# Retention and Fourier mixing layers with modulation and routed experts

A Trainium2 kernel in raw Bass, and a series of changes to it. Each change is traced through the code, then its result is given.

In `phase_heads` each engine, apart from prologues before the loop and closing waits after it, runs its work inside `Fori(0, HEADS)`, four heads. Sync streams weight and modulation chunks through the four slots of `raw`, ScalarE and VectorE split the weight chunks into high and low parts, and TensorE adds three products per pair into the `pj` banks. Each head also makes five modulation rows: VectorE accumulates `macc` starting from `mbias`, TensorE sums it over partitions with `ones`, VectorE copies the sum into the single row `mout`, and gpsimd stores that row to `scr["mod"]`. Order between engines is written by hand with semaphores, whose thresholds inside the loops grow with `h`. `alloc` registers `clear()`, which resets the phase's semaphores when the phase's stack closes.

## The inputs

The reference program's inputs, by name, type and shape:

~~~text
x: float32 [1, 512, 1024]
c: float32 [1, 1024]
ctx: float32 [1, 256, 1024]
c_ctx: float32 [1024]
w_mod: float32 [2, 1024, 6144]
b_mod: float32 [2, 6144]
norm_mix: float32 [2, 1024]
norm_ffn: float32 [2, 1024]
norm_final: float32 [1024]
ret_w_in: float32 [1, 1024, 6144]
ret_decay: float32 [1, 2, 4]
ret_gn: float32 [1, 2048]
ret_w_out: float32 [1, 2048, 1024]
fn_w_out: float32 [1, 1024, 1024]
na_w_qkv: float32 [0, 1024, 3072]
na_rpb: float32 [0, 16, 15, 31]
na_w_out: float32 [0, 1024, 1024]
router_w: float32 [1024, 16]
router_bias: float32 [16]
moe_w_gate: float32 [2, 16, 1024, 1024]
moe_w_up: float32 [2, 16, 1024, 1024]
moe_w_down: float32 [2, 16, 1024, 1024]
~~~

## The kernel

This version passes the check below. Parts that the changes do not touch are left out, as marked.

~~~python
import concourse.bass as bass
from concourse import mybir
from contextlib import ExitStack
F32, F32R = mybir.dt.float32, mybir.dt.float32r
I32, U32 = mybir.dt.int32, mybir.dt.uint32
ALU = mybir.AluOpType
ACT = mybir.ActivationFunctionType
AX = mybir.AxisListType
P = 128
D = 1024
KT = D // P
SEQ, CTX = 512, 256
NX, NC = SEQ // P, CTX // P
NTOK = NX + NC
NMOD = 6
EPS = 1e-6
HEADS, DK, DV = 4, 256, 512
NE, NG, EPG = 16, 4, 4
MAX_OVER = (2 * SEQ) // (P + 1)
NBLK = NE + MAX_OVER
XR = SEQ + 3 * P
XO = SEQ - P
CR = SEQ + P
STRIPS = XR + CR
H = 512
FG = 256
BIG = 1e30
class Count:
    def __init__(self, sem, base=0):
        self.sem, self.n, self.base = sem, 0, base
# ... lines 31 to 34 left out
    def after(self, eng):
        eng.wait_ge(self.sem, self.base + self.n)
def alloc(nc, ctx, tag):
    def sb(name, shape, dt=F32):
        return ctx.enter_context(nc.sbuf_tensor(f"{tag}_{name}", shape, dt))
    sems = []
    def clear():
        nc.clear_and_free_semaphores(sems)
        nc.all_engine_barrier()
    ctx.callback(clear)
    def sem(name):
        sems.append(nc.alloc_semaphore(f"{tag}_{name}"))
        return sems[-1]
    def banks(name, n):
        return [ctx.enter_context(nc.psum_tensor(f"{tag}_{name}{i}", [P, H], F32)) for i in range(n)]
    return sb, sem, banks
def f(ap):
    return ap.bitcast(F32)
def phase_first(nc, a, scr, ident, minus_half, cT, hTh, hTl):
    SL = 2 * D // H
    NCH = 2 * SL
    EW = 2 * XR + 2 * CR
    with ExitStack() as ctx:
# ... lines 58 to 60 left out
        brow = sb("brow", [2, 2 * D])
        dist, dl = sb("dist", [P, EW]), sb("dl", [P, 2 * HEADS])
        t = sb("t", [P, 8, 2 * HEADS])
        ex, strip = sb("ex", [P, EW]), sb("strip", [P, STRIPS])
        xt = sb("xt", [P, NTOK, D])
# ... lines 66 to 78 left out
        with nc.Block() as block:
            @block.sync
            def _(sp):
                sp.dma_start(crow[0:KT, :], a["c"].rearrange("o (k p) -> (o k) p", p=P)).then_inc(s_c, 16)
                sp.dma_start(crow[KT:2 * KT, :], a["c_ctx"].rearrange("(k p) -> k p", p=P)).then_inc(s_c, 16)
                sp.dma_start(ident[:], a["identity"]).then_inc(s_id, 16)
                for c in range(NCH):
                    if c >= 4:
                        sp.wait_ge(chunk_used, c - 3)
                    sp.dma_start(wm[:, c % 4], w_view[c % 2, :, :, (c // 2) * H:(c // 2 + 1) * H]).then_inc(w_in[c], 16)
                sp.wait_ge(row_ready, SL)
                sp.dma_start(scr["mod"][0, :, 0:2 * D], brow[:]).then_inc(mod_out, 16)
                sp.wait_ge(mod_out, 16)
                for s in range(2):
                    for v in (1, 0):
                        sp.dma_start(md[:, 2 * s + v, :],
                                     scr["mod"][0, s:s + 1, v * D:(v + 1) * D].to_broadcast([P, D])).then_inc(md_in, 16)
# ... lines 96 to 122 left out
            def _(act):
# ... lines 124 to 144 left out
                def exps(h):
                    if h:
                        act.wait_ge(strip_ready, h)
                    fwd, bwd = t[:, 7, h:h + 1], t[:, 7, HEADS + h:HEADS + h + 1]
                    act.activation(ex[:, 0:XR], dist[:, 0:XR], ACT.Exp, scale=fwd)
                    act.activation(ex[:, XR:2 * XR], dist[:, XR:2 * XR], ACT.Exp, scale=bwd)
                    act.activation(ex[:, 2 * XR:2 * XR + CR], dist[:, 2 * XR:2 * XR + CR], ACT.Exp, scale=fwd)
                    act.activation(ex[:, 2 * XR + CR:], dist[:, 2 * XR + CR:], ACT.Exp, scale=bwd).then_inc(e_ready, 1)
                for h in range(HEADS):
                    exps(h)
                for tb in range(NTOK):
# ... lines 156 to 161 left out
            def _(pool):
                pool.dma_start(dl[:], a["ret_decay"].rearrange("o a h -> o (a h)").to_broadcast([P, 2 * HEADS])
                               ).then_inc(s_dl, 16)
                pool.memset(minus_half[:], -0.5).then_inc(half_ok, 1)
                pool.wait_ge(half_ok, 1)
                pool.wait_ge(ms, 1)
                pool.tensor_tensor(rs[:], ss[:], minus_half[:, 0:NTOK], ALU.pow).then_inc(rs_ready, 1)
                for h in range(HEADS):
                    pool.wait_ge(strip_ready, h + 1)
                    pool.dma_start(scr["strips"][h], strip[:]).then_inc(strip_out, 16)
                    pool.wait_ge(strip_out, 16 * h + 16)
# ... lines 173 to 232 left out
                        n = 2 * tb + half
                        dve.wait_ge(hi, n + 1)
                        dst = slice(4 * half, 4 * half + 4)
                        dve.tensor_tensor(hTl[:, dst, tb * P:(tb + 1) * P],
                                          pT[n % 4][:, :].rearrange("p (k c) -> p k c", k=4),
                                          f(hTh[:, dst, tb * P:(tb + 1) * P]), ALU.subtract).then_inc(lo, 1)
def three(pe, out, lhs, rhs, start, stop):
    pe.matmul(out, lhs[0], rhs[0], start=start, stop=False)
    pe.matmul(out, lhs[0], rhs[1], start=False, stop=False)
    return pe.matmul(out, lhs[1], rhs[0], start=False, stop=stop)
def phase_heads(nc, a, scr, ident, minus_half, cT, hTh, hTl):
    CPS = 4
    NCH = 3 * CPS
    NSL = 2 * NTOK + NX
    MH = 5
    ITEMS = []
    for c in range(CPS, NCH + CPS):
        ITEMS.append(("w", c, 0))
        if c < CPS + MH:
            ITEMS += [("m", c - CPS, q) for q in range(4)]
    NIT = len(ITEMS)
    RING = 4
    assert NIT % RING == 0 and CPS == RING
    at_item = {it: r for r, it in enumerate(ITEMS)}
    arrivals, seen = {}, [2] * RING
    for r, it in enumerate(ITEMS):
        seen[r % RING] += 2 if it[0] == "w" and it[1] >= NCH else 1
        arrivals[it] = seen[r % RING]
    per_turn = [n - 2 for n in seen]
    with ExitStack() as ctx:
        sb, sem, banks = alloc(nc, ctx, "heads")
        raw = sb("raw", [P, RING, 2, H])
        wh, wl = sb("wh", [P, RING, 2, H], F32R), sb("wl", [P, RING, 2, H], F32R)
        rope = sb("rope", [P, NX, 2, 2, DK // 4])
        rt = sb("rt", [P, 2, 4, 2, 2, DK // 4])
        qk = sb("qk", [P, NX, 2, 2, 2, DK // 4])
        kc = sb("kc", [P, NC, DK])
        qh, ql = sb("qh", [P, 2, SEQ], F32R), sb("ql", [P, 2, SEQ], F32R)
        kh, kl = sb("kh", [P, 2, NTOK * P], F32R), sb("kl", [P, 2, NTOK * P], F32R)
        vh, vl = sb("vh", [P, NTOK, DV], F32R), sb("vl", [P, NTOK, DV], F32R)
        gs, gn = sb("gs", [P, NX, DV]), sb("gn", [P, DV])
        strip = sb("strip", [P, STRIPS])
        af = sb("af", [P, 2, SEQ])
        ah, al = sb("ah", [P, 2, SEQ], F32R), sb("al", [P, 2, SEQ], F32R)
        og = sb("og", [P, NX, DV])
        bst, mv, pad = sb("bst", [P, NX, 6]), sb("mv", [P, NX, 4]), sb("pad", [1, 1])
        macc, mbias, mout = sb("macc", [P, 2, H]), sb("mbias", [P, H]), sb("mout", [1, H])
        ones, zero = sb("ones", [P, 1]), sb("zero", [P, D // 8])
        pj, pS = banks("pj", NTOK), banks("pS", 2)
        raw_in = [sem(f"raw_in{i}") for i in range(RING)]
        rope_in, strip_in, gn_in, set_ok = sem("rope_in"), sem("strip_in"), sem("gn_in"), sem("constants_set")
        hi, consumed, chunk_used, proj = sem("w_hi"), sem("raw_consumed"), sem("chunk_used"), sem("projected")
        rope_read, kc_read, rotated = sem("rope_read"), sem("ctx_key_read"), sem("rotated")
        v_hi, v_lo, g_read, g_ready = sem("v_hi"), sem("v_lo"), sem("gate_read"), sem("gate_ready")
        qkt, qkt_hi, qkt_lo = sem("qk_transposed"), sem("qkT_hi"), sem("qkT_lo")
        s_done, a_f, a_hi, a_lo = sem("scores_done"), sem("att_f32"), sem("att_hi"), sem("att_lo")
        av, o_done, o_read, ms, rstd = sem("av_done"), sem("o_done"), sem("o_read"), sem("o_var"), sem("o_rstd")
        normed, gated, dv, zero_out = sem("o_normed"), sem("gated"), sem("dve_steps"), sem("zero_out")
        bias_in, m_first, m_sum, m_row, m_out = (sem(n) for n in ("mod_bias_in", "mod_first", "mod_summed", "mod_row", "mod_out"))
        row_free, pool_pad = sem("mod_row_free"), sb("pool_pad", [1, 1])
        m_acc, m_step = sem("mod_accumulated"), sem("mod_steps")
        g_out = [sem(f"gated_out{i}") for i in range(NX)]
        w1 = a["ret_w_in"].rearrange("o (k p) n -> p (o k) n", p=P)
        wm = [a["w_mod"][lay].rearrange("(k p) n -> p k n", p=P) for lay in range(2)]
        xs_rows, ys_rows = (scr[n].rearrange("(b p) (q d) -> b p q d", p=P, q=8) for n in ("xs", "ys"))
        b_mod = a["b_mod"].rearrange("(o l) n -> o (l n)", o=1)
        def mod_at(h, v):
            return (0, h * (2 * H) + (2 * D + v * H)) if v < 2 else (1, h * (3 * H) + (v - 2) * H)
        with nc.Block() as block:
            @block.sync
            def _(sp):
                def load_w(h, c, slot):
                    s, cc = c % NCH // CPS, c % CPS
                    if s == 0:
                        for part in range(2):
                            sp.dma_start(raw[:, slot, :, part * DK:(part + 1) * DK],
                                         w1[:, 2 * cc:2 * cc + 2, bass.ds(h * DK + (c // NCH) * DK + part * D, DK)]
                                         ).then_inc(raw_in[slot], 16)
                    else:
                        sp.dma_start(raw[:, slot], w1[:, 2 * cc:2 * cc + 2, bass.ds(h * DV + 2 * s * D, DV)]
                                     ).then_inc(raw_in[slot], 16)
                for c in range(CPS):
                    load_w(0, c, c)
                sp.dma_start(rope[:], a["rope"].rearrange("p t (a b c) -> p t a b c", a=2, b=2)).then_inc(rope_in, 16)
                sp.wait_ge(set_ok, 1)
                sp.dma_start(mbias[0:1, :], a["b_mod"][0:1, 2 * D:2 * D + H]).then_inc(bias_in, 16)
                with sp.Fori(0, HEADS) as h:
                    for r, it in enumerate(ITEMS):
                        sp.wait_ge(consumed, h * NIT + r + 1)
                        if it[0] == "w":
                            load_w(h, it[1], r % RING)
                        else:
                            lay, col = mod_at(h, it[1])
                            sp.dma_start(raw[:, r % RING], wm[lay][:, 2 * it[2]:2 * it[2] + 2, bass.ds(col, H)]
                                         ).then_inc(raw_in[r % RING], 16)
                            if it[2] == 2:
                                lay, col = mod_at(h, it[1] + 1) if it[1] + 1 < MH else mod_at(h + 1, 0)
                                sp.wait_ge(m_first, h * MH + it[1] + 1)
                                sp.dma_start(mbias[0:1, :], b_mod[:, bass.ds(lay * NMOD * D + col, H)]
                                             ).then_inc(bias_in, 16)
                        if it == ("w", 9, 0):
                            sp.wait_ge(g_ready, h * NX + 1)
                            sp.wait_ge(a_lo, h * NTOK + 1)
                            sp.dma_start(strip[:], scr["strips"][bass.ds(h, 1)].rearrange("o p w -> (o p) w")
                                         ).then_inc(strip_in, 16)
                            sp.dma_start(gn[:], a["ret_gn"][0:1, bass.ds(h * DV, DV)].to_broadcast([P, DV])
                                         ).then_inc(gn_in, 16)
                sp.wait_ge(bias_in, 16 * (HEADS * MH + 1))
            @block.tensor
            def _(pe):
                with pe.Fori(0, HEADS) as h:
                    def transpose_qk(t):
                        if t < NX:
                            pe.wait_ge(rotated, h * NX + t + 1)
                        else:
                            pe.wait_ge(kc_read, h * NC + t - NX + 1)
                        if t >= 2:
                            pe.wait_ge(qkt_lo, h * NTOK + t - 1)
                        for i in range(0 if t < NX else 2, 4):
                            src = (qk[:, t, i // 2, i % 2].rearrange("p b c -> p (b c)") if t < NX
                                   else kc[:, t - NX, (i - 2) * P:(i - 1) * P])
                            last = pe.transpose(pS[t % 2][:, i * P:(i + 1) * P], src, ident[:])
                        last.then_inc(qkt, 1)
                    def sum_mod(v):
                        if v >= 2:
                            pe.wait_ge(m_row, h * MH + v - 1)
                        pe.wait_ge(m_acc, h * MH + v + 1)
                        pe.matmul(pS[v % 2][0:1, :], ones[:], macc[:, v % 2], start=True, stop=True).then_inc(m_sum, 1)
                    for c in range(NCH):
                        s, cc = c // CPS, c % CPS
                        if c < CPS:
                            pe.wait_ge(consumed, h * NIT + c + 1)
                        else:
                            pe.wait_ge(consumed, h * NIT + RING + at_item["w", c, 0] + 1)
                        for t in range(NX if s == 2 else NTOK):
                            if cc == 0:
                                if s == 0 and t < NX:
                                    pe.wait_ge(o_read, h * NX + t + 1)
                                elif s == 1 and t < NX:
                                    pe.wait_ge(rope_read, h * NX + t + 1)
                                elif s == 1:
                                    pe.wait_ge(kc_read, h * NC + t - NX + 1)
                                elif s == 2:
                                    pe.wait_ge(v_lo, h * NTOK + t + 1)
                            c0 = DK if s == 0 and t >= NX else 0
                            for k in range(2):
                                kk = 2 * cc + k
                                last = three(pe, pj[t][:, c0:H],
                                             (hTh[:, kk, t * P:(t + 1) * P], hTl[:, kk, t * P:(t + 1) * P]),
                                             (wh[:, cc, k, c0:H], wl[:, cc, k, c0:H]),
                                             kk == 0, kk == KT - 1)
                            if cc == CPS - 1:
                                last.then_inc(proj, 1)
                        if cc < CPS - 1:
                            last.then_inc(chunk_used, 1)
                        if c in (2, 3, 4, 6, 7):
                            sum_mod({2: 0, 3: 1, 4: 2, 6: 3, 7: 4}[c])
                        if c == 8:
                            pe.wait_ge(m_row, h * MH + MH)
                        if 8 <= c < 11:
                            transpose_qk(2 * (c - 8))
                            transpose_qk(2 * (c - 8) + 1)
                    pe.wait_ge(qkt_lo, h * NTOK + NTOK)
                    pe.wait_ge(v_lo, h * NTOK + NTOK)
                    def scores(j):
                        for kk in range(2):
                            last = three(pe, pS[j % 2][:, :],
# ... lines 400 to 431 left out
                act.activation(wh[:, cc], raw[:, slot], ACT.Copy).then_inc(hi, 1)
            @block.scalar
            def _(act):
                for s in g_out:
                    act.nop().then_inc(s, 1)
                for c in range(CPS):
                    split_hi(act, 0, c)
                with act.Fori(0, HEADS) as h:
                    def qkT_hi(t):
                        act.wait_ge(qkt, h * NTOK + t + 1)
                        cols = slice(t * P, (t + 1) * P)
                        if t < NX:
                            act.activation(qh[:, :, cols], pS[t % 2][:, 0:2 * P].rearrange("p (i c) -> p i c", c=P),
                                           ACT.Copy)
                        act.activation(kh[:, :, cols], pS[t % 2][:, 2 * P:].rearrange("p (i c) -> p i c", c=P),
                                       ACT.Copy).then_inc(qkt_hi, 1)
                    def att_hi(j):
                        act.wait_ge(a_f, h * NTOK + j + 1)
                        if j >= 2:
                            act.wait_ge(av, h * (NTOK - 1) + j - 1)
                        act.activation(ah[:, j % 2], af[:, j % 2], ACT.Copy).then_inc(a_hi, 1)
                    for c in (4, 5, 6):
                        split_hi(act, h, c)
                    for t in range(NX, NTOK):
                        act.wait_ge(proj, h * NSL + t + 1)
                        act.activation(kc[:, t - NX], pj[t][:, DK:H], ACT.Copy).then_inc(kc_read, 1)
                    for c in (7, 8, 9, 10):
                        split_hi(act, h, c)
                    for t in range(NTOK):
                        act.wait_ge(proj, h * NSL + NTOK + t + 1)
                        act.activation(vh[:, t], pj[t][:, :], ACT.Copy).then_inc(v_hi, 1)
                    for n, c in enumerate((11, 12, 13)):
                        split_hi(act, h, c)
                        qkT_hi(2 * n)
                        qkT_hi(2 * n + 1)
                    split_hi(act, h, 14)
                    for t in range(NX):
                        act.wait_ge(proj, h * NSL + 2 * NTOK + t + 1)
                        act.activation(gs[:, t], pj[t][:, :], ACT.Silu).then_inc(g_read, 1)
                    att_hi(0)
                    split_hi(act, h, 15)
                    for j in range(1, NTOK):
                        att_hi(j)
                    for i in range(NX):
                        act.wait_ge(g_out[i], h * 16 + 1)
                        act.wait_ge(o_done, h * NX + i + 1)
                        act.activation(og[:, i], pj[i][:, :], ACT.Copy).then_inc(o_read, 1)
                    for i in range(NX):
                        act.wait_ge(gated, h * NX + i + 1)
                        act.dma_start(scr["gated"][i * P:(i + 1) * P, bass.ds(h * DV, DV)], og[:, i]
                                      ).then_inc(g_out[i], 16)
                for s in g_out:
                    act.wait_ge(s, 16 * HEADS + 1)
            @block.gpsimd
            def _(pool):
                pool.memset(ones[:], 1.0)
                pool.memset(zero[:], 0.0)
                pool.memset(mbias[:], 0.0).then_inc(set_ok, 1)
                pool.nop().then_inc(g_ready, 1)
                pool.nop().then_inc(row_free, 1)
                pool.wait_ge(set_ok, 1)
                src = zero[:].rearrange("p (q d) -> p q d", q=1).to_broadcast([P, 8, D // 8])
                for b in range(NBLK + 1):
                    pool.dma_start(xs_rows[b], src).then_inc(zero_out, 16)
                for b in range(NE + 1, NBLK + 1):
                    pool.dma_start(ys_rows[b], src).then_inc(zero_out, 16)
                with pool.Fori(0, HEADS) as h:
                    def store_mod(v):
                        pool.wait_ge(m_row, h * MH + v + 1)
                        lay, col = mod_at(h, v)
                        pool.dma_start(scr["mod"][lay, 0:1, bass.ds(col, H)], mout[:]).then_inc(m_out, 16)
                        pool.wait_ge(m_out, h * (16 * MH) + 16 * v + 16)
                        pool.tensor_tensor(pool_pad[:], ones[0:1, :], ones[0:1, :], ALU.mult).then_inc(row_free, 1)
                    store_mod(0)
                    for t in range(NX):
                        pool.wait_ge(rope_read, h * NX + t + 1)
                        m = rt[:, t % 2]
                        pool.tensor_tensor(qk[:, t, :, :, 0], m[:, 0], m[:, 1], ALU.subtract)
                        pool.tensor_tensor(qk[:, t, :, :, 1], m[:, 2], m[:, 3], ALU.add).then_inc(rotated, 1)
                    for v in range(1, MH):
                        store_mod(v)
                    pool.wait_ge(gn_in, h * 16 + 16)
                    for t in range(NX):
                        pool.wait_ge(g_read, h * NX + t + 1)
                        pool.tensor_tensor(gs[:, t], gs[:, t], gn[:], ALU.mult).then_inc(g_ready, 1)
                    for i in range(NX):
                        pool.wait_ge(ms, h * NX + i + 1)
                        pool.tensor_tensor(mv[:, i, 3:4], mv[:, i, 2:3], minus_half[:, 0:1], ALU.pow
                                           ).then_inc(rstd, 1)
                pool.wait_ge(zero_out, 16 * (NBLK + 1 + MAX_OVER))
                pool.wait_ge(m_out, 16 * HEADS * MH)
            @block.vector
            def _(dve):
                def split_lo(h, c):
                    dve.wait_ge(hi, h * NCH + c + 1)
                    slot = c if c < CPS else at_item["w", c, 0] % RING
                    dve.tensor_tensor(wl[:, c % CPS], raw[:, slot], f(wh[:, c % CPS]), ALU.subtract
                                      ).then_inc(consumed, 1)
                dve.nop().then_inc(o_read, NX)
                dve.nop().then_inc(a_lo, 1)
                for c in range(CPS):
                    split_lo(0, c)
                dve.wait_ge(rope_in, 16)
                with dve.Fori(0, HEADS) as h:
                    def weigh_mod(v):
                        dve.wait_ge(bias_in, h * (16 * MH) + 16 * v + 16)
                        steps = 0
                        for k in range(KT):
                            it = ("m", v, k // 2)
                            slot = at_item[it] % RING
                            if k % 2 == 0:
                                dve.wait_ge(raw_in[slot], h * (16 * per_turn[slot]) + 16 * arrivals[it])
                            if k == 0:
                                if v >= 2:
                                    dve.wait_ge(m_sum, h * MH + v - 1)
                            elif k == 1:
                                dve.wait_ge(m_first, h * MH + v + 1)
                            elif k % 2:
                                dve.wait_ge(m_step, h * (3 * MH) + v * 3 + k // 2)
                            else:
                                dve.wait_ge(consumed, h * NIT + RING + at_item[it])
                            ins = dve.scalar_tensor_tensor(macc[:, v % 2], raw[:, slot, k % 2], cT[:, k:k + 1],
                                                           mbias[:] if k == 0 else macc[:, v % 2], ALU.mult, ALU.add)
                            if k == 0:
                                ins.then_inc(m_first, 1)
                            elif k % 2 == 0:
                                ins.then_inc(m_step, 1)
                            elif k < KT - 1:
                                ins.then_inc(consumed, 1)
                            else:
                                ins.then_inc(m_acc, 1)
                        dve.wait_ge(m_acc, h * MH + v + 1)
                        dve.memset(pad[:], 0.0).then_inc(consumed, 1)
                    def row_mod(v):
                        dve.wait_ge(m_sum, h * MH + v + 1)
                        dve.wait_ge(row_free, h * MH + v + 1)
                        dve.tensor_copy(mout[:], pS[v % 2][0:1, :]).then_inc(m_row, 1)
                    def rotate(t):
                        dve.wait_ge(proj, h * NSL + t + 1)
                        if t >= 2:
                            dve.wait_ge(rotated, h * NX + t - 1)
                        m = rt[:, t % 2]
                        src = pj[t][:, :].rearrange("p (q s b c) -> p q s b c", q=2, s=2, b=2)
                        cos = rope[:, t, 0:1].to_broadcast([P, 2, 2, DK // 4])
                        sin = rope[:, t, 1:2].to_broadcast([P, 2, 2, DK // 4])
                        dve.tensor_tensor(m[:, 0], src[:, :, :, 0], cos, ALU.mult)
                        dve.tensor_tensor(m[:, 1], src[:, :, :, 1], sin, ALU.mult)
                        dve.tensor_tensor(m[:, 2], src[:, :, :, 0], sin, ALU.mult)
                        dve.tensor_tensor(m[:, 3], src[:, :, :, 1], cos, ALU.mult).then_inc(rope_read, 1)
                    def qkT_lo(t):
                        dve.wait_ge(qkt_hi, h * NTOK + t + 1)
                        cols = slice(t * P, (t + 1) * P)
                        if t < NX:
                            dve.tensor_tensor(ql[:, :, cols], pS[t % 2][:, 0:2 * P].rearrange("p (i c) -> p i c", c=P),
                                              f(qh[:, :, cols]), ALU.subtract)
                        dve.tensor_tensor(kl[:, :, cols], pS[t % 2][:, 2 * P:].rearrange("p (i c) -> p i c", c=P),
                                          f(kh[:, :, cols]), ALU.subtract).then_inc(qkt_lo, 1)
                    def att(j):
                        at = XO - j * P if j < NX else XR + P - (j - NX) * P
                        dve.wait_ge(s_done, h * NTOK + j + 1)
                        dve.scalar_tensor_tensor(af[:, j % 2], pS[j % 2][:, :], DK ** -0.5, strip[:, at:at + SEQ],
                                                 ALU.mult, ALU.mult).then_inc(a_f, 1)
                        dve.wait_ge(a_hi, h * NTOK + j + 1)
                        dve.tensor_tensor(al[:, j % 2], af[:, j % 2], f(ah[:, j % 2]), ALU.subtract
                                          ).then_inc(a_lo, 1)
                    split_lo(h, 4)
                    weigh_mod(0)
                    split_lo(h, 5)
                    weigh_mod(1)
                    row_mod(0)
                    split_lo(h, 6)
                    weigh_mod(2)
                    for t in range(NX):
                        rotate(t)
                    row_mod(1)
                    split_lo(h, 7)
                    weigh_mod(3)
                    row_mod(2)
                    split_lo(h, 8)
                    weigh_mod(4)
                    split_lo(h, 9)
                    split_lo(h, 10)
                    row_mod(3)
                    row_mod(4)
                    for t in range(NTOK):
                        dve.wait_ge(v_hi, h * NTOK + t + 1)
                        dve.tensor_tensor(vl[:, t], pj[t][:, :], f(vh[:, t]), ALU.subtract).then_inc(v_lo, 1)
                    for n, c in enumerate((11, 12, 13)):
                        split_lo(h, c)
                        qkT_lo(2 * n)
                        qkT_lo(2 * n + 1)
                    split_lo(h, 14)
                    dve.wait_ge(strip_in, h * 16 + 16)
                    att(0)
                    split_lo(h, 15)
# ... lines 627 to 646 left out
def project_residual(nc, a, scr, tag, layer, kt, w_view, gT, x_src, res, ident, gated=None):
    RING = 4
# ... lines 649 to 664 left out
            def _(sp):
                if gated is not None:
                    for t in range(NX):
                        sp.dma_start(rows[:, t], gated[t * P:(t + 1) * P, :]).then_inc(rows_in[t], 16)
                for k in range(kt):
                    if k >= RING:
                        sp.wait_ge(lo, k - RING + 1)
                    sp.dma_start(raw[:, k % RING], w_view[:, k, :]).then_inc(raw_in[k % RING], 16)
                    if k == 3:
                        sp.dma_start(gate[:], scr["mod"][layer, 0:1, 2 * D:3 * D].to_broadcast([P, D])
                                     ).then_inc(gate_in, 16)
                        if xin is not None:
                            sp.dma_start(xin[:], x_src.rearrange("(t p) d -> p t d", p=P)).then_inc(x_in, 16)
# ... lines 678 to 703 left out
            def _(act):
                for n in range(groups):
                    t, q = n // (kt // 4), n % (kt // 4)
                    act.wait_ge(tr, n + 1)
                    act.activation(gT[0][:, 4 * q:4 * q + 4, t * P:(t + 1) * P],
                                   acc[n % (2 * NX)][:, :].rearrange("p (k c) -> p k c", k=4), ACT.Copy
                                   ).then_inc(g_hi, 1)
                for k in range(kt):
                    act.wait_ge(raw_in[k % RING], 16 * (k // RING + 1))
                    if k >= RING:
                        act.wait_ge(used, k - RING + 1)
                    act.activation(wh[:, k % RING], raw[:, k % RING], ACT.Copy).then_inc(hi, 1)
# ... lines 716 to 740 left out
def phase_route(nc, a, scr, ident, minus_half, layer, res, dest, wk, table):
    with ExitStack() as ctx:
# ... lines 743 to 763 left out
        with nc.Block() as block:
            @block.sync
            def _(sp):
                for v in range(2):
                    sp.dma_start(md[:, v], scr["mod"][layer, 0:1, (3 + v) * D:(4 + v) * D].to_broadcast([P, D])
                                 ).then_inc(in_tok, 16)
                sp.dma_start(nm[:], a["norm_ffn"][layer:layer + 1, :].to_broadcast([P, D])).then_inc(in_tok, 16)
                sp.dma_start(rw[:], a["router_w"].rearrange("(k p) e -> p k e", p=P)).then_inc(in_c, 16)
                sp.dma_start(bias[:], a["router_bias"].rearrange("(o e) -> o e", o=1).to_broadcast([P, NE])
                             ).then_inc(in_c, 16)
                sp.dma_start(order[:], a["order"].to_broadcast([P, NE + NG + MAX_OVER + 1])).then_inc(in_c, 16)
                sp.dma_start(below[:], a["below"].rearrange("s p c -> p s c")).then_inc(in_c, 16)
# ... lines 776 to 792 left out
            def _(pool):
                pool.wait_ge(ms, 1)
                pool.tensor_tensor(rs[:], ss[:], minus_half[:, 0:NX], ALU.pow).then_inc(rs_ok, 1)
                pool.wait_ge(placed, 1)
                for t in range(NX):
                    for s in range(2):
                        pool.indirect_dma_start(
                            out=scr["xs"], out_offset=bass.IndirectOffsetOnAxis(ap=dest[:, 0, s, t:t + 1].bitcast(U32), axis=0),
                            in_=tok[:, t], in_offset=None, bounds_check=(NBLK + 1) * P - 1, oob_is_err=False
                        ).then_inc(sent, 16)
                pool.wait_ge(sent, 16 * 2 * NX)
# ... lines 804 to 834 left out
            def _(dve):
# ... lines 836 to 916 left out
                step(dve.tensor_copy(table[:], tf[:]))
                dve.nop().then_inc(placed, 1)
def phase_experts(nc, a, scr, ident, layer, table):
    RAW, RING = 12, 8
    NCH = 3 * KT
    with ExitStack() as ctx:
# ... lines 923 to 937 left out
        def turns(eng, body, bound):
            with eng.Fori(0, NBLK) as b:
                with eng.If(b < bound):
                    body(b)
                with eng.Else():
                    eng.nop()
            eng.nop()
        with nc.Block() as block:
            @block.sync
            def _(sp):
                bound = sp.value_load(table[0:1, NBLK:NBLK + 1], min_val=NE, max_val=NBLK)
                sp.dma_start(xb[:], xs[0]).then_inc(x_in, 16)
                def body(b):
                    e = sp.value_load(table[0:1, bass.ds(b, 1)], min_val=0, max_val=NE - 1)
                    for c in range(NCH):
                        sp.wait_ge(lo, b * NCH + c + 1)
                        sp.dma_start(raw[:, c % RAW],
                                     weights[c // KT][bass.ds(e, 1), :, c % KT, :].rearrange("o p n -> (o p) n")
                                     ).then_inc(raw_in[c % RAW], 16)
                        if c == 4:
                            sp.wait_ge(x_t, b * 2 + 2)
                            sp.dma_start(xb[:], xs[bass.ds(b + 1, 1)].rearrange("o p d -> (o p) d")).then_inc(x_in, 16)
                turns(sp, body, bound)
            @block.tensor
            def _(pe):
                pe.nop().then_inc(used, RING)
                bound = pe.value_load(table[0:1, NBLK:NBLK + 1], min_val=NE, max_val=NBLK)
                def transpose_x():
# ... lines 966 to 1005 left out
            def _(act):
# ... lines 1007 to 1014 left out
                def store(b):
# ... lines 1016 to 1020 left out
                    act.dma_start(ys[bass.ds(b, 1)].rearrange("o p d -> (o p) d"), yb[:]).then_inc(y_out, 16)
                act.nop().then_inc(y_out, 1)
                def body(b):
                    for c in range(NCH):
# ... lines 1025 to 1044 left out
            def _(dve):
                dve.nop().then_inc(lo, RAW)
                bound = dve.value_load(table[0:1, NBLK:NBLK + 1], min_val=NE, max_val=NBLK)
                def x_parts(n0):
# ... lines 1049 to 1085 left out
            def _(pool):
                for t in range(NX):
                    for s in range(2):
                        pool.indirect_dma_start(
                            out=yg[:, s, t], out_offset=None, in_=scr["ys"],
                            in_offset=bass.IndirectOffsetOnAxis(ap=dest[:, 1, s, t:t + 1].bitcast(U32), axis=0),
                            bounds_check=(NBLK + 1) * P - 1, oob_is_err=False).then_inc(got[s][t], 16)
                for t in range(NX):
                    pool.wait_ge(ms, t + 1)
                    pool.tensor_tensor(rs[:, t:t + 1], ss[:, t:t + 1], minus_half[:, 0:1], ALU.pow).then_inc(rs_ok, 1)
            @block.sync
            def _(sp):
                sp.dma_start(gate[:], scr["mod"][layer, 0:1, 5 * D:6 * D].to_broadcast([P, D])).then_inc(c_in, 16)
                sp.dma_start(nm[:], norm_row.to_broadcast([P, D])).then_inc(c_in, 16)
                if mod_layer is not None:
                    for v in range(2):
                        sp.dma_start(md[:, v], scr["mod"][mod_layer, 0:1, v * D:(v + 1) * D].to_broadcast([P, D])
                                     ).then_inc(c_in, 16)
                else:
                    for t in range(NX):
                        sp.wait_ge(normed, t + 1)
                        sp.dma_start(a["out"][0, t * P:(t + 1) * P, :], yg[:, 0, t]).then_inc(outs, 16)
                    sp.wait_ge(outs, 16 * NX)
            @block.scalar
            def _(act):
                for t in range(NX):
                    act.wait_ge(res_ok, t + 1)
                    if t >= 2:
                        act.wait_ge(sq, t - 1)
                    act.activation(junk[:, t % 2], res[:, t], ACT.Square, accum_out=ss[:, t:t + 1]).then_inc(sq, 1)
                if mod_layer is not None:
                    for t in range(NX):
                        act.wait_ge(h_f32, t + 1)
                        act.activation(hh[:, t], yg[:, 0, t], ACT.Copy).then_inc(h_hi, 1)
# ... lines 1120 to 1149 left out
def phase_fourier(nc, a, hh, hl, fh, fl):
    with ExitStack() as ctx:
# ... lines 1152 to 1162 left out
        NGR = D // FG
        with nc.Block() as block:
            @block.sync
            def _(sp):
                for s in range(2):
                    sp.dma_start(raw[:, s], a["dft_seq"][s].rearrange("(t p) n -> p t n", p=P)).then_inc(c_in[s], 16)
                sp.dma_start(gr[:], a["dft_chan"].rearrange("s (k p) n -> p s k n", p=P)).then_inc(c_in[2], 16)
# ... lines 1170 to 1200 left out
            def _(act):
                for i, (r, h_, l_) in enumerate(tables):
                    act.wait_ge(c_in[i], 16)
                    act.activation(h_, r, ACT.Copy).then_inc(hi, 1)
                for g in range(NGR):
                    for n in range(4):
                        act.wait_ge(u_done, g * 4 + n + 1)
                        if g:
                            act.wait_ge(f_done, g * 2)
                        act.activation(uh[:, n // 2, n % 2], pU[n][:, :], ACT.Copy).then_inc(u_hi, 1)
                    for n in range(g * 2, g * 2 + 2):
                        act.wait_ge(f_done, n + 1)
                        act.activation(fh[:, n], pF[n % 4][:, :], ACT.Copy).then_inc(f_hi, 1)
            @block.vector
            def _(dve):
                for i, (r, h_, l_) in enumerate(tables):
                    dve.wait_ge(hi, i + 1)
                    dve.tensor_tensor(l_, r, f(h_), ALU.subtract).then_inc(lo, 1)
                for g in range(NGR):
                    for n in range(4):
                        dve.wait_ge(u_hi, g * 4 + n + 1)
                        dve.tensor_tensor(ul[:, n // 2, n % 2], pU[n][:, :], f(uh[:, n // 2, n % 2]), ALU.subtract
                                          ).then_inc(u_lo, 1)
                    for n in range(g * 2, g * 2 + 2):
                        dve.wait_ge(f_hi, n + 1)
                        dve.tensor_tensor(fl[:, n], pF[n % 4][:, :], f(fh[:, n]), ALU.subtract).then_inc(f_lo, 1)
def build(nc, a):
    def dram(name, shape):
        return nc.dram_tensor(name, shape, F32, kind="Internal").ap()
    scr = {"mod": dram("mod_scr", (2, 2, NMOD * D)), "strips": dram("strips_scr", (HEADS, P, STRIPS)),
           "gated": dram("gated_scr", (SEQ, HEADS * DV)),
           "xs": dram("xs_scr", ((NBLK + 1) * P, D)), "ys": dram("ys_scr", ((NBLK + 1) * P, D))}
    with ExitStack() as ctx:
        def keep(name, shape, dt=F32):
            return ctx.enter_context(nc.sbuf_tensor(name, shape, dt))
        ident, minus_half = keep("ident", [P, P]), keep("minus_half", [P, 8])
        cT = keep("cT", [P, 2 * KT])
        with nc.sbuf_tensor("hTh", [P, KT, NTOK * P], F32R) as hTh, nc.sbuf_tensor("hTl", [P, KT, NTOK * P], F32R) as hTl:
# ... lines 1239 to 1243 left out
        KO = HEADS * DV // P
        with nc.sbuf_tensor("gTh", [P, KO, SEQ], F32R) as gTh, nc.sbuf_tensor("gTl", [P, KO, SEQ], F32R) as gTl:
# ... lines 1246 to 1249 left out
        with nc.sbuf_tensor("fh", [P, KT, SEQ], F32R) as fh, nc.sbuf_tensor("fl", [P, KT, SEQ], F32R) as fl:
            with nc.sbuf_tensor("h2h", [P, NX, D], F32R) as h2h, nc.sbuf_tensor("h2l", [P, NX, D], F32R) as h2l:
# ... lines 1252 to 1259 left out
_INS = ["x", "c", "ctx", "c_ctx", "w_mod", "b_mod", "norm_mix", "norm_ffn", "norm_final", "ret_w_in", "ret_decay",
        "ret_gn", "ret_w_out", "fn_w_out", "router_w", "router_bias", "moe_w_gate", "moe_w_up", "moe_w_down"]
def shape_constants():
# ... lines 1263 to 1276 left out
    return {
        "identity": np.eye(P), "distances": distances, "rope": rope,
        "dft_seq": np.stack([np.cos(a), np.sin(a)]) / np.sqrt(SEQ),
        "dft_chan": np.stack([np.cos(g), -np.sin(g)]) / np.sqrt(FG),
        "below": np.stack([np.tril(np.ones((P, P)), -1).T, np.ones((P, P))]),
        "order": np.concatenate([NE - np.arange(NE), NG - np.arange(NG), np.arange(MAX_OVER + 1)])[None],
    }
def kernel(**inputs):
# ... lines 1285 to 1292 left out
    for name, arr in given.items():
        arrays[f"in_{name}_dram"] = arr
        args[name] = nc.dram_tensor(f"in_{name}_dram", arr.shape, _mybir.dt.from_np(arr.dtype),
                                    kind="ExternalInput").ap()
    args["out"] = nc.dram_tensor("out_0_dram", (1, SEQ, D), _mybir.dt.float32, kind="ExternalOutput").ap()
# ... lines 1298 to 1301 left out
~~~

## The check

Each version is built for the chip and then run in the instruction-level simulator with its race detector on. The run must end, and the outputs must be finite and agree with the reference within bounds. A version can fail by a data race (a PSUM bank conflict among them), a semaphore race, a deadlock, NaN or inf, wrong values, a read of memory that it has not written, or a refusal by the build. The simulator fills memory that was never written with NaN and refuses most reads of bytes that still belong to an earlier tile.

## Change 1, to the kernel above

~~~diff
--- before.py
+++ after.py
@@ -488,7 +488,6 @@
                 pool.memset(zero[:], 0.0)
                 pool.memset(mbias[:], 0.0).then_inc(set_ok, 1)
                 pool.nop().then_inc(g_ready, 1)
-                pool.nop().then_inc(row_free, 1)
                 pool.wait_ge(set_ok, 1)
                 src = zero[:].rearrange("p (q d) -> p q d", q=1).to_broadcast([P, 8, D // 8])
                 for b in range(NBLK + 1):
@@ -500,8 +499,6 @@
                         pool.wait_ge(m_row, h * MH + v + 1)
                         lay, col = mod_at(h, v)
                         pool.dma_start(scr["mod"][lay, 0:1, bass.ds(col, H)], mout[:]).then_inc(m_out, 16)
-                        pool.wait_ge(m_out, h * (16 * MH) + 16 * v + 16)
-                        pool.tensor_tensor(pool_pad[:], ones[0:1, :], ones[0:1, :], ALU.mult).then_inc(row_free, 1)
                     store_mod(0)
                     for t in range(NX):
                         pool.wait_ge(rope_read, h * NX + t + 1)
@@ -564,7 +561,7 @@
                         dve.memset(pad[:], 0.0).then_inc(consumed, 1)
                     def row_mod(v):
                         dve.wait_ge(m_sum, h * MH + v + 1)
-                        dve.wait_ge(row_free, h * MH + v + 1)
+                        dve.wait_ge(m_out, h * (16 * MH) + 16 * v)
                         dve.tensor_copy(mout[:], pS[v % 2][0:1, :]).then_inc(m_row, 1)
                     def rotate(t):
                         dve.wait_ge(proj, h * NSL + t + 1)
~~~

The change drops the `row_free` handshake and `store_mod`'s own wait for its store, and `row_mod` now waits directly on `m_out`. Two things are to be checked: whether the threshold `h * (16 * MH) + 16 * v` holds each copy into `mout` until the previous store has read it, and whether at most one store counted by `m_out` is in flight at any such wait.

With `MH = 5`, `row_mod(v)` of head h makes copy n = 5h + v, and its threshold `h * (16 * MH) + 16 * v` equals 16n. Each store adds 16 to `m_out`, so copy n asks for stores 0 to n - 1. Copy 0 asks for 0; copy 5, the first of head 1, asks for 80. The Trainium skill's DMA page states that the full count means all data has landed, so store n - 1 has read `mout` before copy n overwrites it.

`store_mod` issues store n only after `pool.wait_ge(m_row, h * MH + v + 1)`, which copy n satisfies. While copy n waits, store n is not yet issued, and store n - 1 was issued only after copy n - 1 had seen 16(n - 1). One store at most is in flight, and no later store's early increments can fill the count.

No circle arises: store 0 and `row_mod(0)` stand before the rotations on their queues, and rows 1 to 4 stand after. `pool.wait_ge(m_out, 16 * HEADS * MH)` covers all 20 stores.

Verdict: it passes the check.

Result: the version passed the check.

## Change 2, on top of change 1

This one passes the check and is taken as given; a later change starts from it.

~~~diff
--- before.py
+++ after.py
@@ -289,7 +289,6 @@
         av, o_done, o_read, ms, rstd = sem("av_done"), sem("o_done"), sem("o_read"), sem("o_var"), sem("o_rstd")
         normed, gated, dv, zero_out = sem("o_normed"), sem("gated"), sem("dve_steps"), sem("zero_out")
         bias_in, m_first, m_sum, m_row, m_out = (sem(n) for n in ("mod_bias_in", "mod_first", "mod_summed", "mod_row", "mod_out"))
-        row_free, pool_pad = sem("mod_row_free"), sb("pool_pad", [1, 1])
         m_acc, m_step = sem("mod_accumulated"), sem("mod_steps")
         g_out = [sem(f"gated_out{i}") for i in range(NX)]
         w1 = a["ret_w_in"].rearrange("o (k p) n -> p (o k) n", p=P)
~~~

## Change 3, on top of change 2

~~~diff
--- before.py
+++ after.py
@@ -336,7 +336,6 @@
                                          ).then_inc(strip_in, 16)
                             sp.dma_start(gn[:], a["ret_gn"][0:1, bass.ds(h * DV, DV)].to_broadcast([P, DV])
                                          ).then_inc(gn_in, 16)
-                sp.wait_ge(bias_in, 16 * (HEADS * MH + 1))
             @block.tensor
             def _(pe):
                 with pe.Fori(0, HEADS) as h:
~~~

The change removes the sync engine's wait on `bias_in` after its loop over the heads. Two things are to be checked: whether each load that `weigh_mod` uses has landed in `mbias` before it is read, and whether every load of `mbias`, the last one included, is known to be complete before `clear()` resets `bias_in` and the buffer is released.

`weigh_mod(v)` of head h reads `mbias[:]` at `k == 0`, for row n = 5h + v, behind a wait for 16(n + 1) on `bias_in`. Load 0 precedes sync's loop. Load n + 1 goes out only after `sp.wait_ge(m_first, h * MH + it[1] + 1)`, which the `k == 0` operation of row n satisfies. At each wait only loads 0 to n have been issued, so the count means that load n has landed, and the reads hold.

Sync issues 1 + 4 * 5 = 21 loads. The last, at `it[1]` = 4 of head 3, takes `mod_at(h + 1, 0)`, a row for a fifth head that is never run. VectorE's highest wait is 240 + 64 + 16 = 320, which covers 20 loads. The wait that covered the last was the deleted one.

Waits on later loads are on other semaphores and do not order this load's increments of `bias_in`. `clear()` resets `bias_in` before its barrier, unordered against that load's 16 increments. Reuse of the bytes of `mbias` comes after the clear.

Verdict: it fails with a semaphore race.

Result: the version failed with a semaphore race.

~~~text
SemaphoreRace: Pool (I-2357) clears semaphore 135:heads_mod_bias_in from 336 to 0 but is not ordered after these increments of it, which may then land after it:
  SP (I-721) (incremented it to 336)
~~~

## Change 4, on top of change 1

~~~diff
--- before.py
+++ after.py
@@ -337,7 +337,6 @@
                                          ).then_inc(strip_in, 16)
                             sp.dma_start(gn[:], a["ret_gn"][0:1, bass.ds(h * DV, DV)].to_broadcast([P, DV])
                                          ).then_inc(gn_in, 16)
-                sp.wait_ge(bias_in, 16 * (HEADS * MH + 1))
             @block.tensor
             def _(pe):
                 with pe.Fori(0, HEADS) as h:
@@ -488,6 +487,7 @@
                 pool.memset(zero[:], 0.0)
                 pool.memset(mbias[:], 0.0).then_inc(set_ok, 1)
                 pool.nop().then_inc(g_ready, 1)
+                pool.nop().then_inc(row_free, 1)
                 pool.wait_ge(set_ok, 1)
                 src = zero[:].rearrange("p (q d) -> p q d", q=1).to_broadcast([P, 8, D // 8])
                 for b in range(NBLK + 1):
~~~

The change removes the sync engine's closing wait on `bias_in` and adds a gpsimd `nop` that increments `row_free` once. Two things are to be checked: whether the increment of `row_free`, which no instruction awaits, is ordered before `clear()` resets it, and whether every load into `mbias` has completed before `bias_in` is cleared and `mbias` is released.

The new `nop` stands on gpsimd's queue before `pool.wait_ge(set_ok, 1)` and the loop over heads. The Trainium skill's PSUM page says that a nop executes on the sequencer itself, so its increment involves no transfer. The `rotated` increments come later on that queue. TensorE waits for them in `transpose_qk`, VectorE in `rotate(2)`, ScalarE through `qkt`. Sync waits in head 1 for `g_ready` of 5, four of which follow the `nop`. Every engine is thus ordered behind the increment of `row_free`, and the clear comes later still.

Loads into `mbias` number one before sync's loop and five per head, 21 in all. `weigh_mod` waits for 16(5h + v + 1), at most 320, which covers 20. Load 21, issued in head 3 with `mod_at(h + 1, 0)`, feeds no row; the deleted `sp.wait_ge` was what covered it.

Sync now finishes its queue with no wait for that load's increments of `bias_in`. `clear()` then resets `bias_in` while 16 increments may still arrive: a semaphore race. Reuse of the bytes of `mbias` comes only in instructions after the clear.

Verdict: it fails with a semaphore race.

Result: the version failed with a semaphore race.

~~~text
SemaphoreRace: Pool (I-2358) clears semaphore 135:heads_mod_bias_in from 336 to 0 but is not ordered after these increments of it, which may then land after it:
  SP (I-721) (incremented it to 336)
~~~
